# A change to a kernel

A Trainium2 kernel in Tile for eight cores. Each change is traced through the code before it is run; then its result is given, and at the end why.

## The inputs

From the reference program:

~~~python
D_MODEL = 1024
BATCH = 1
SEQ = 512
DEPTH = 2
BLOCK = 128
EPS = 1e-6
NEG = -1e30
MLA_HEADS = 8
MLA_Q_RANK = 256
MLA_KV_RANK = 128
MLA_NOPE = 64
MLA_ROPE = 32
MLA_V = 64
MLA_WIDTH = MLA_HEADS * MLA_V
ROPE_THETA = 10000.0
SWA_HEADS = 8
SWA_KV_HEADS = 2
SWA_GROUP = SWA_HEADS // SWA_KV_HEADS
SWA_HEAD_DIM = 64
SWA_WINDOW = 128
SWA_WIDTH = SWA_HEADS * SWA_HEAD_DIM
SWA_KV_WIDTH = SWA_KV_HEADS * SWA_HEAD_DIM
DIFF_HEADS = 4
DIFF_HEAD_DIM = 64
DIFF_WIDTH = DIFF_HEADS * 2 * DIFF_HEAD_DIM
REL_BUCKETS = 32
REL_MAX_DIST = 128
REL_HEADS = SWA_HEADS + DIFF_HEADS
N_BRANCH = 3
IN_SPLITS = (MLA_Q_RANK, MLA_KV_RANK, MLA_ROPE, MLA_WIDTH,
             SWA_WIDTH, SWA_KV_WIDTH, SWA_KV_WIDTH, SWA_WIDTH,
             DIFF_WIDTH, DIFF_WIDTH, DIFF_WIDTH, DIFF_WIDTH,
             N_BRANCH * D_MODEL)
IN_COLS = sum(IN_SPLITS)
kernel_name = "hybrid_mla_swa_diff_encoder"
_drawn_inputs = setup_float32
def setup_float32(seed: int = 0) -> dict:
    key = jax.random.key(0)
    ks = jax.random.split(key, 24)
    D, L = D_MODEL, DEPTH
    nrm = jax.random.normal
    f32 = jnp.float32
    return {
        "x": nrm(ks[0], (BATCH, SEQ, D), f32),
        "c": nrm(ks[1], (BATCH, D), f32),
        "w_ada": nrm(ks[2], (L, D, 3 * D), f32) * (0.5 * D ** -0.5),
        "b_ada": nrm(ks[3], (L, 3 * D), f32) * 0.01,
        "g_pre": 1.0 + 0.1 * nrm(ks[4], (L, D), f32),
        "g_post": 1.0 + 0.1 * nrm(ks[5], (L, D), f32),
        "w_in": nrm(ks[6], (L, D, IN_COLS), f32) * D ** -0.5,
        "g_q": 1.0 + 0.1 * nrm(ks[7], (L, MLA_Q_RANK), f32),
        "w_uq": nrm(ks[8], (L, MLA_Q_RANK, MLA_HEADS * (MLA_NOPE + MLA_ROPE)), f32) * MLA_Q_RANK ** -0.5,
        "g_kv": 1.0 + 0.1 * nrm(ks[9], (L, MLA_KV_RANK), f32),
        "w_ukv": nrm(ks[10], (L, MLA_KV_RANK, MLA_HEADS * (MLA_NOPE + MLA_V)), f32) * MLA_KV_RANK ** -0.5,
        "sink": nrm(ks[11], (L, SWA_HEADS), f32) * 0.5,
        "lam_q1": nrm(ks[12], (L, DIFF_HEAD_DIM), f32) * 0.1,
        "lam_k1": nrm(ks[13], (L, DIFF_HEAD_DIM), f32) * 0.1,
        "lam_q2": nrm(ks[14], (L, DIFF_HEAD_DIM), f32) * 0.1,
        "lam_k2": nrm(ks[15], (L, DIFF_HEAD_DIM), f32) * 0.1,
        "g_sub": 1.0 + 0.1 * nrm(ks[16], (L, 2 * DIFF_HEAD_DIM), f32),
        "w_o_mla": nrm(ks[17], (L, MLA_WIDTH, D), f32) * MLA_WIDTH ** -0.5,
        "w_o_swa": nrm(ks[18], (L, SWA_WIDTH, D), f32) * SWA_WIDTH ** -0.5,
        "w_o_diff": nrm(ks[19], (L, DIFF_WIDTH, D), f32) * DIFF_WIDTH ** -0.5,
        "w_out": nrm(ks[20], (L, D, D), f32) * D ** -0.5,
        "rel_bias": nrm(ks[21], (REL_BUCKETS, REL_HEADS), f32) * 0.5,
    }
def setup_float32(seed=0):
    import zlib
    import numpy as np
    out = dict(_drawn_inputs(seed))
    spreads = {}
    factors = {'b_ada': 3.018,
     'g_q': 8.0,
     'g_kv': 3.418,
     'sink': 32.763,
     'lam_q1': 3.156,
     'lam_k2': 13.18,
     'lam_q2': 2.846,
     'g_sub': 3.778,
     'rel_bias': 3.085}
    for name, (base, spread) in spreads.items():
        noise = np.random.default_rng([zlib.crc32(name.encode()), seed]).standard_normal(out[name].shape)
        drawn = base * np.exp(spread * noise) if base else spread * noise
        out[name] = __import__('jax').numpy.asarray(drawn.astype(out[name].dtype))
    for name, factor in factors.items():
        out[name] = (out[name] * factor).astype(out[name].dtype)
    return out
def setup_inputs():
    return {k: jnp.asarray(v).astype(jnp.bfloat16) for k, v in setup_float32(0).items()}
~~~

## The kernel

This version passes the check below. Parts that the changes do not touch are left out, as marked.

~~~python
import math
from contextlib import ExitStack
import ml_dtypes
import numpy as np
import concourse.bass as bass
from concourse import mybir
BF = mybir.dt.bfloat16
F32 = mybir.dt.float32
ACT = mybir.ActivationFunctionType
ALU = mybir.AluOpType
AX = mybir.AxisListType
D = 1024
S = 512
L = 2
EPS = 1e-6
NEG = -1e30
O_ZA = 416
O_QB = 928
O_KB = 1440
O_ZB = 1696
O_QC = 2208
O_KC = 2720
O_VC = 3232
O_ZC = 3744
O_G = 4256
GROUP = [list(range(8))]
def input_shard_spec():
    c = ("core_a", "core_b", "hbm")
    return {
        "w_ada": (None, None, c),
        "w_uq": (None, None, c),
        "w_ukv": (None, None, c),
        "sink": (None, c),
        "w_o_mla": (None, None, c),
        "w_o_swa": (None, None, c),
        "w_o_diff": (None, None, c),
    }
def _bucket(rel):
    nb, mx = 16, 8
    base = np.where(rel > 0, nb, 0)
    n = np.abs(rel)
    nf = np.maximum(n, 1).astype(np.float32)
    large = mx + (np.log(nf / np.float32(mx)) / np.float32(math.log(128 / mx)) * np.float32(nb - mx)).astype(np.int32)
    large = np.minimum(large, nb - 1)
    return base + np.where(n < mx, n, large)
# ... lines 46 to 69 left out
def kernel(tc, ins, outs):
# ... lines 71 to 79 left out
    d_bd = nc.dram_tensor("bias_rows", [128, 768], BF)
    d_bs = nc.dram_tensor("band_rows", [128, 512], BF)
# ... lines 82 to 88 left out
    with ExitStack() as es:
# ... lines 90 to 94 left out
        def pj_tile(shape=(128, 512)):
            return ps_pj.tile(list(shape), F32, name="pj")
        def sm_tile(shape, dt):
            return ps_sm.tile(shape, dt, name="sm")
        class Exchanges:
            def __init__(self, dsts):
                self.es = ExitStack()
                self.cc = self.es.enter_context(tc.collective(replica_groups=GROUP, shared_outs=dsts, sems=len(dsts)))
                self.left = list(self.cc.sems)
            def send(self, dst, src, pattern, kind="repeat"):
                sem = self.left.pop(0)
                inc = self.cc.remote_dma_broadcast_einops(dst, src, remote_sem=sem, **{kind: pattern})
                self.cc.wait_inc(sem, inc, acquire=[dst])
            def close(self):
                self.es.close()
        T = nc.tensor
        V = nc.vector
        A = nc.scalar
        P = nc.gpsimd
# ... lines 114 to 117 left out
        def wd(out, in_, depth=3):
            i = sd(out=out, in_=in_)
            if len(issued) >= depth:
                tc.add_manual_dep(i.ins, issued[-depth].ins.name, sync_dep, reason="pace")
            issued.append(i)
            return i
        def hold(i, after):
            tc.add_manual_dep(i.ins, after.ins.name, sync_dep, reason="pace")
        mg = [wp.tile([128, 8, 4], F32, name=f"mg{l}") for l in range(L)]
        hT1 = wp.tile([128, 2, 8, 4, 64], BF, name="hT1")
        def dests(l):
            lrG = wp.tile([128, 8, 6, 64], BF, name=f"lrG{l}", tag="lrG")
            odG = wp.tile([128, 8, 256], BF, name=f"odG{l}", tag="odG")
            oG = wp.tile([128, 8, 512], BF, name=f"oG{l}", tag="oG")
            mG = wp.tile([128, 8, 64], BF, name=f"mG{l}", tag="mG")
            return lrG, odG, oG, mG
        def opened(l, before, after, mid=()):
            t = dests(l)
            lrG, odG, oG, mG = t
            return t, Exchanges(before[:1] + [lrG[:]] + before[1:] + list(mid) + [odG[:], oG[64:128], oG[0:64, :, 0:256], oG[0:64, :, 256:512], mG[:]] + after)
        vdG = []
        dst0, xc0 = opened(0, [mg[0][:], mg[1][:]], [hT1[:, 0], hT1[:, 1]])
        cT = wp.tile([128, 8], BF, name="cT")
        A.dma_start(out=cT[:], in_=ins["c"][0, :].rearrange("(p k) -> p k", p=128))
        x_bf = wp.tile([128, 512], BF, name="x_bf")
        xall = wp.tile([128, 8, 1024], BF, name="xall", tag="wout")
        xb = [xall[:, b] for b in range(4)]
        tabc = wp.tile([33, 12], BF, name="tabc")
        V.memset(tabc[:], NEG)
        A.dma_start(out=tabc[0:32, :], in_=ins["rel_bias"][:, :])
        ident = wp.tile([128, 128], BF, name="ident")
        A.dma_start(out=ident[:], in_=d_ident[:, :])
        warm = wp.tile([1, 2], F32, name="warm")
        V.memset(warm[:], 0.0)
        A.activation(out=warm[:], in_=warm[:], func=ACT.Exp)
        wada = [None, None]
        def load_ada(l, f):
            t = wp.tile([128, 8, 384], BF, name=f"wada{l}", tag="wada")
            f(out=t[:], in_=ins["w_ada"][l].rearrange("(p k) c -> p k c", k=8))
            wada[l] = t
        stg = [wp.tile([64, 128], BF, name="stg0"), wp.tile([24, 128], BF, name="stg1")]
        def stage(i, r0, names):
            for n, m in names:
                P.dma_start(out=stg[i][r0:r0 + 2 * m, :], in_=ins[n].rearrange("l (j p) -> (l j) p", p=128))
                r0 += 2 * m
        lt = wp.tile([1, 4, 128], BF, name="lamt")
        skt = wp.tile([1, 2], BF, name="skt")
# ... lines 165 to 167 left out
        W = [dict() for _ in range(L)]
        def win(l, name, offs, n, after=None):
            t = wp.tile([128, 8, n * len(offs) if isinstance(offs, list) else n], BF, name=f"w{name}{l}", tag="wg" if name == "g" else f"w{name}{l}")
            src = ins["w_in"][l]
            offs = offs if isinstance(offs, list) else [offs]
            for i in (2, 0, 1) if name == "g" else range(len(offs)):
                off = offs[i]
                d = wd(t[:, :, n * i:n * i + n], src[:, bass.ds(off, n)].rearrange("(k p) c -> p k c", p=128))
                if after is not None:
                    hold(d, after)
                    after = None
            W[l][name] = t
        load_ada(0, sd)
        onehot = wp.tile([33, 1280], BF, name="onehot")
# ... lines 182 to 185 left out
        wlr = [wp.tile([128, 8, 672], BF, name=f"wlr{l}") for l in range(L)]
        def load_lr1(l, after=None):
            t = wlr[l]
            i = wd(t[:, :, 0:416], ins["w_in"][l][:, 0:416].rearrange("(k p) c -> p k c", p=128))
            W[l]["lr"] = t
            if after is not None:
                hold(i, after)
        def load_out(l, after):
            if l == 0:
                load_ada(1, lambda out, in_: hold(wd(out, in_), after))
                load_lr2(1)
            else:
                s = ins["w_out"][1].rearrange("(k p) c -> p k c", p=128)
                hold(wd(W[1]["wout"][:, 6:8, :], s[:, 6:8, :]), after)
        def load_mid(l, after):
            if l == 0:
                win(0, "zc", O_ZC + dh * 128, 128, after)
                own_rows()
                load_g(0)
                load_o(0)
            else:
                win(1, "zc", O_ZC + dh * 128, 128)
                load_g(1, after)
                load_o(1)
        def load_late(l, after):
            if l == 0:
                load_lr1(1, after)
                win(1, "kc", O_KC + dh * 128, 128)
                win(1, "qc", O_QC + dh * 128, 128)
                win(1, "vc", O_VC + dh * 128, 128)
        def load_lr2(l):
            return wd(wlr[l][:, :, 416:672], ins["w_in"][l][:, O_KB:O_KB + 256].rearrange("(k p) c -> p k c", p=128))
        def load_g(l, after=None):
            win(l, "g", [O_G + b * 1024 + pid * 128 for b in range(3)], 128, after)
        def load_o(l):
            w = W[l]
            wo = wp.tile([128, 8, 128], BF, name=f"woms{l}", tag="woms")
            wd(wo[0:64], ins["w_o_mla"][l].rearrange("(r p) c -> p r c", p=64))
            wd(wo[64:128], ins["w_o_swa"][l].rearrange("(r p) c -> p r c", p=64))
            wdf = wp.tile([128, 4, 128], BF, name=f"wod{l}", tag="wod")
            wd(wdf[:], ins["w_o_diff"][l].rearrange("(r p) c -> p r c", p=128))
            wt = wp.tile([128, 8, 1024], BF, name=f"wout{l}", tag="wout")
            s = ins["w_out"][l].rearrange("(k p) c -> p k c", p=128)
            for q in range(4 - l):
                wd(wt[:, 2 * q:2 * q + 2, :], s[:, 2 * q:2 * q + 2, :])
            w["woms"], w["wod"], w["wout"] = wo, wdf, wt
        ssq4 = wp.tile([128, 4, 2], F32, name="ssq4")
        V.memset(ssq4[:], 0.0)
        onesb = wp.tile([1, 128], F32, name="onesb")
        V.memset(onesb[:], 1.0)
        mm_ = [wp.tile([128, 4], F32, name=f"mm{l}") for l in range(L)]
        for m in mm_:
            V.memset(m[:], 0.0)
        lrb = wp.tile([128, 512], BF, name="lrb")
        V.memset(lrb[:], 0.0)
        mhalf = wp.tile([128, 2], F32, name="mhalf")
        V.memset(mhalf[:], -0.5)
        th = wp.tile([128, 8], F32, name="c_th")
        A.activation(out=th[:], in_=cT[:], func=ACT.Tanh, scale=0.5)
        V.tensor_scalar(out=th[:], in0=th[:], scalar1=0.5, scalar2=0.5, op0=ALU.mult, op1=ALU.add)
        cact = wp.tile([128, 8], BF, name="c_act")
        V.tensor_tensor(out=cact[:], in0=th[:], in1=cT[:], op=ALU.mult)
        def rsqrt(dst, ssq):
            pe = tp.tile([128, 1], F32, name="pe1", bufs=2)
            V.tensor_scalar(out=pe[:], in0=ssq, scalar1=EPS, scalar2=None, op0=ALU.add)
            P.tensor_tensor(out=dst, in0=pe[:], in1=mhalf[:, 0:1], op=ALU.pow)
        def pair_rsqrt2(ssq):
            pp = sm_tile([128, 1], F32)
            for c in range(2):
                mm(pp[:], lhsT=pair[:], rhs=ssq[:, c:c + 1], start=(c == 0), stop=(c == 1))
            pe = tp.tile([128, 1], F32, name="pe", bufs=2)
            V.tensor_scalar(out=pe[:], in0=pp[:], scalar1=EPS, scalar2=None, op0=ALU.add)
            r = tp.tile([128, 1], F32, name="rn", bufs=2)
            P.tensor_tensor(out=r[:], in0=pe[:], in1=mhalf[:, 0:1], op=ALU.pow)
            return r
        def transposes(xf, r, nt):
            xr = tp.tile([128, 512], BF, name="xr")
            n = 4 // nt
            pt = [sm_tile([128, n, 128], BF) for i in range(nt)]
            for j in range(4):
                if j % n == 0:
                    q = slice(128 * j, 128 * (j + n))
                    V.tensor_scalar(out=xr[:, q], in0=xf[:, q], scalar1=r[:], scalar2=None, op0=ALU.mult)
                T.transpose(pt[j // n][:, j % n, :], xr[:, 128 * j:128 * j + 128], ident[:])
            return pt
        sxx = wp.tile([128, 1], F32, name="sxx")
        st = wp.tile([128, 88], F32, name="stT")
        MOD = [None, None]
        def ada(l):
            ps = sm_tile([128, 4], F32)
            for j in range(3):
                for k in range(8):
                    mm(ps[:, j:j + 1], lhsT=wada[l][:, k, 128 * j:128 * j + 128], rhs=cact[:, k:k + 1], start=(k == 0), stop=(k == 7))
            last = V.tensor_copy(mm_[l][:, 0:3], ps[:, 0:3])
            xc0.send(mg[l][:], mm_[l][:], "R p f -> S p R f")
            return last
        def mod(l):
            md = wp.tile([128, 24], F32, name=f"mod{l}")
            V.tensor_tensor(out=md[:].rearrange("p (r j) -> p r j", j=3), in0=mg[l][:, :, 0:3],
                            in1=st[:, 24 * l:24 * l + 24].rearrange("p (r j) -> p r j", j=3), op=ALU.add)
            av = wp.tile([128, 8], F32, name=f"av{l}")
            V.scalar_tensor_tensor(out=av[:], in0=md[:, 8:16], scalar=1.0, in1=st[:, 48 + 8 * l:56 + 8 * l], op0=ALU.add, op1=ALU.mult)
            MOD[l] = (av, md)
        GG = [None, None]
        def gate_gg(l):
            av, md = MOD[l]
            gg = wp.tile([128, 8], BF, name=f"gg{l}")
            V.scalar_tensor_tensor(out=gg[:], in0=md[:, 16:24], scalar=0.25, in1=st[:, 64 + 8 * l:72 + 8 * l], op0=ALU.mult, op1=ALU.mult)
            GG[l] = gg
        def gate_rows(l):
            gg = GG[l]
            ps = pj_tile()
            for k in range(8):
                h, j = divmod(k, 4)
                mm(ps[64 * h:64 * h + 64, 128 * j:128 * j + 128], lhsT=gg[:, k:k + 1].broadcast_to([128, 64]), rhs=ident[:], start=True, stop=True)
            G = wp.tile([128, 512], F32, name=f"G{l}")
            A.copy(G[:], ps[:])
            W[l]["G"] = G
        tabb = wp.tile([33, 2, 128], BF, name="tabb")
        bv = wp.tile([128, 1280], BF, name="bv", tag="wg")
        BS = wp.tile([128, 384], BF, name="B_swa")
        BD = wp.tile([128, 2, 512], BF, name="BD")
        def bias_row(c):
            v, nk, lo, n = ((0, 32, 0, 512), (0, 32, 512, 256), (1, 33, 768, 512))[c]
            ps = pj_tile()
            mm(ps[:, 0:n], lhsT=tabb[0:nk, v, :], rhs=onehot[0:nk, lo:lo + n], start=True, stop=True)
            return A.copy(bv[:, lo:lo + n], ps[:, 0:n])
        def skewed(dst, src, w, off):
            n = dst.shape[-1]
            P.dma_start(out=dst, in_=bass.AP(src, off, [[w - 1, 128], [1, n]]))
        wuq = wp.tile([128, L, 2, 96], BF, name="wuq")
        wukv = wp.tile([128, L, 128], BF, name="wukv")
        sel = wp.tile([128, 128], BF, name="sel")
        ropet = wp.tile([128, 512], F32, name="ropet")
        V.memset(ropet[0:64, :], 1.0)
        prm = wp.tile([128, 4], F32, name="prm")
        def load_up():
            for l in range(L):
                P.dma_start(out=wuq[:, l], in_=ins["w_uq"][l].rearrange("(j p) c -> p j c", p=128))
            P.dma_start(out=wukv[:], in_=ins["w_ukv"].rearrange("l p c -> p l c"))
        def lambdas():
            pr = tp.tile([1, 2, 128], F32, name="lamp")
            P.tensor_tensor(out=pr[:], in0=lt[:, 0:4:2, :], in1=lt[:, 1:4:2, :], op=ALU.mult)
            ls = tp.tile([1, 2, 2], F32, name="lams")
            jl = tp.tile([1, 64], F32, name="lamj")
            for i in range(2):
                for l in range(L):
                    A.activation(out=jl[:], in_=pr[:, i, 64 * l:64 * l + 64], func=ACT.Copy, accum_out=ls[:, i, l:l + 1])
            ex = tp.tile([1, 2, 2], F32, name="lame")
            A.activation(out=ex[:], in_=ls[:], func=ACT.Exp)
            row = tp.tile([1, 4], F32, name="prow")
            P.tensor_tensor(out=row[:, 0:2], in0=ex[:, 1, :], in1=ex[:, 0, :], op=ALU.subtract)
# ... lines 338 to 341 left out
        def lambdas_mm(row):
            ps = sm_tile([128, 4], F32)
            mm(ps[:], lhsT=onesb[:], rhs=row[:], start=True, stop=True)
            V.tensor_copy(prm[:], ps[:])
            for l in range(L):
                W[l]["nlam"], W[l]["sink"] = prm[:, l:l + 1], prm[:, 2 + l:3 + l]
        def columns(i):
            n = (64, 24)[i]
            pst = sm_tile([128, n], BF)
            T.transpose(pst[:], stg[i][:], ident[0:n, 0:n])
            return lambda: V.tensor_copy(st[:, 64 * i:64 * i + n], pst[:])
        def fold(l):
            gs = wp.tile([128, 1], F32, name=f"gsub{l}")
            P.tensor_scalar(out=gs[:], in0=st[:, 86 + l:87 + l], scalar1=1.0 - (0.8 - 0.6 * math.exp(-0.3 * l)), scalar2=None, op0=ALU.mult)
            W[l]["gsub"] = gs
            uqs = wp.tile([128, 2, 128], BF, name=f"wuqs{l}")
            for j in range(2):
                g = st[:, 80 + 2 * l + j:81 + 2 * l + j]
                for d0, d1, s0 in ((0, 96, 0), (96, 112, 80), (112, 128, 64)):
                    P.tensor_scalar(out=uqs[:, j, d0:d1], in0=wuq[:, l, j, s0:s0 + d1 - d0], scalar1=g, scalar2=None, op0=ALU.mult)
            ukvs = wp.tile([128, 128], BF, name=f"wukvs{l}")
            P.tensor_scalar(out=ukvs[:], in0=wukv[:, l, :], scalar1=st[:, 84 + l:85 + l], scalar2=None, op0=ALU.mult)
            W[l]["uq"], W[l]["ukv"] = uqs, ukvs
        rn4 = wp.tile([128, 4], F32, name="rn4")
        pe4 = wp.tile([128, 4], F32, name="pe4")
        xr4 = [xall[:, 4 + b] for b in range(4)]
        jkA = tp.tile([128, 1024], BF, name="jkA", tag="f2a")
        jkV = tp.tile([128, 1024], BF, name="jkV", tag="f2b")
        def sq_act(b, lo, hi, s):
            A.activation(out=jkA[:, lo:hi], in_=xb[b][:, lo:hi], func=ACT.Square, scale=1.0 / 32, accum_out=ssq4[:, b, s:s + 1])
        def sq_dve(b, lo, hi, s):
            V.tensor_tensor_reduce(out=jkV[:, lo:hi], in0=xb[b][:, lo:hi], in1=xb[b][:, lo:hi], scale=1.0 / D, scalar=0.0,
                                   op0=ALU.mult, op1=ALU.add, accum_out=ssq4[:, b, s:s + 1])
        def norm4(b0):
            s = slice(b0, b0 + 2)
            V.tensor_tensor(out=pe4[:, s], in0=ssq4[:, s, 0], in1=ssq4[:, s, 1], op=ALU.add)
            V.tensor_scalar(out=pe4[:, s], in0=pe4[:, s], scalar1=EPS, scalar2=None, op0=ALU.add)
            P.tensor_tensor(out=rn4[:, s], in0=pe4[:, s], in1=mhalf[:], op=ALU.pow)
        ptx = [[None] * 8, [None] * 8]
        def xr_T(b):
            xi = V.tensor_scalar(out=xr4[b], in0=xb[b], scalar1=rn4[:, b:b + 1], scalar2=None, op0=ALU.mult)
            t, c = b // 2, 128 * (b % 2)
            if c == 0:
                for ks in ((0, 1, 2, 3), (4, 5, 6, 7)):
                    pt = ps_pj.tile([128, 4, 256], BF, name="pj")
                    for i, k in enumerate(ks):
                        ptx[t][k] = pt[:, i, :]
            for k in range(8):
                T.transpose(ptx[t][k][:, c:c + 128], xr4[b][:, 128 * k:128 * k + 128], ident[:])
            return xi
        hT0 = wp.tile([128, 2, 8, 4, 64], BF, name="hT0")
        def h_ev(t, k):
            dst = hT0[:, k // 4, 4 * t:4 * t + 4, k % 4, :]
            src = ptx[t][k].rearrange("p (r t) -> p r t", r=4)
            if k >= 4:
                A.activation(out=dst, in_=src, func=ACT.Identity, scale=av[:, k:k + 1], bias=md[:, k:k + 1])
            else:
                V.tensor_scalar(out=dst, in0=src, scalar1=av[:, k:k + 1], scalar2=md[:, k:k + 1], op0=ALU.mult, op1=ALU.add)
        last = ada(0)
        krt = wp.tile([128, 64], F32, name="krt")
        sd(out=krt[64:128, :], in_=d_krtab[bass.ds(pid * 64, 64), :])
        win(0, "kc", O_KC + dh * 128, 128, after=last)
        load_lr1(0)
        for v, c in enumerate((pidp // 2 + 8, pidp)):
            P.tensor_copy(tabb[:, v, :], tabc[:, bass.ds(c, 1)].broadcast_to([33, 128]))
        sq_act(0, 0, 1024, 0)
        sq_dve(1, 0, 1024, 0)
        norm4(0)
        cols = columns(0)
        sq_act(2, 0, 512, 0)
        sq_dve(2, 512, 1024, 1)
        sq_act(3, 0, 512, 0)
        sq_dve(3, 512, 1024, 1)
        norm4(2)
        bias_row(0)
        bias_row(1)
        P.dma_start(out=d_bd[:, :], in_=bv[:, 0:768])
        P.dma_start(out=skt[:], in_=ins["sink"].rearrange("l h -> h l"))
        stage(1, 0, (("g_post", 8), ("g_q", 2)))
        for i in range(2):
            skewed(BD[:, i, :], d_bd, 768, 255 - 128 * i)
        stage(1, 20, (("g_kv", 1), ("g_sub", 1)))
        load_up()
        xr_T(0)
        xr_T(1)
        cols()
        mod(0)
        av, md = MOD[0]
        hold(load_lr2(0), xr_T(2))
        win(0, "qc", O_QC + dh * 128, 128)
        win(0, "vc", O_VC + dh * 128, 128)
        sd(out=sel[:], in_=d_sel[bass.ds(kvg * 128, 128), :])
        xr_T(3)
        for t in range(2):
            for k in range(8):
                h_ev(t, k)
        hOwn0 = wp.tile([128, 8, 64], BF, name="hOwn0")
        V.tensor_copy(hOwn0[:].rearrange("p (a k) t -> p a k t", a=2).unsqueeze(2), hT0[:, :, bass.ds(pidv, 1), :, :])
        pair = wp.tile([128, 128], F32, name="pair")
        for h in range(2):
            r = slice(64 * h, 64 * h + 64)
            V.tensor_copy(pair[r, :].rearrange("p (a b) -> p a b", a=2), ident[r, r].unsqueeze(1).broadcast_to([64, 2, 64]))
        bias_row(2)
        P.dma_start(out=d_bs[:, :], in_=bv[:, 768:1280])
        def keep_warm(n):
            ps = pj_tile()
            for i in range(n):
                mm(ps[:], lhsT=ident[:], rhs=BD[:, 0, :], start=True, stop=True)
        def band(b):
            lo, hi = max(0, b - 1), min(4, b + 2)
            return lo, hi, lo - (b - 1)
        def layer(l, hT, hOwn, xf, exchanges):
            w = W[l]
            state = [None, None]
            def after_lr():
                state[0], state[1] = exchanges()
            first, last = l == 0, l == L - 1
            def hs(k, lo=0, hi=8):
                return hT[:, k // 4, lo:hi, k % 4, :]
            kTd = tp.tile([128, 512], BF, name="kTd")
            hH = tp.tile([128, 2, 4, 4, 64], BF, name="hH")
            def half_copy():
                for a in range(2):
                    V.tensor_copy(hH[:, a], hT[:, a, bass.ds(halfv * 4, 4), :, :])
            def do_lr():
                psa, ps = pj_tile(), pj_tile()
                for k in range(8):
                    mm(psa[0:64, 0:256], lhsT=hOwn[:, k, :], rhs=w["lr"][:, k, 0:256], start=(k == 0), stop=(k == 7))
                    mm(ps[64:128, 0:416], lhsT=hOwn[:, k, :], rhs=w["lr"][:, k, 256:672], start=(k == 0), stop=(k == 7))
                sq = tp.tile([128, 1], F32, name="lr_sq")
                jk = tp.tile([128, 256], BF, name="lr_jk")
                A.activation(out=jk[0:64, :], in_=psa[0:64, 0:256], func=ACT.Square, scale=1.0 / 16, accum_out=sq[0:64, :])
                A.activation(out=jk[64:128, 0:128], in_=ps[64:128, 0:128], func=ACT.Square, scale=math.sqrt(1.0 / 128), accum_out=sq[64:128, :])
                rr = tp.tile([128, 1], F32, name="lr_r")
                rsqrt(rr[:], sq[:])
                ka = tp.tile([128, 32], F32, name="kr_a")
                kb = tp.tile([128, 32], F32, name="kr_b")
                hi = slice(64, 128)
                A.copy(lrb[hi, 128:384], ps[hi, 160:416])
                V.tensor_tensor(out=ka[hi, :], in0=ps[hi, 128:160], in1=krt[hi, 0:32], op=ALU.mult)
                V.tensor_tensor(out=kb[hi, 0:16], in0=ps[hi, 144:160], in1=krt[hi, 32:48], op=ALU.mult)
                V.tensor_tensor(out=kb[hi, 16:32], in0=ps[hi, 128:144], in1=krt[hi, 48:64], op=ALU.mult)
                V.tensor_tensor(out=lrb[hi, 448:480], in0=ka[hi, :], in1=kb[hi, :], op=ALU.add)
                if not first:
                    after_lr()
                    half_copy()
                A.activation(out=lrb[0:64, 0:256], in_=psa[0:64, 0:256], func=ACT.Copy, scale=rr[0:64, :])
                V.tensor_scalar(out=lrb[hi, 0:128], in0=ps[hi, 0:128], scalar1=rr[hi, :], scalar2=None, op0=ALU.mult)
            def do_kc():
                ps = pj_tile()
                if first:
                    for t in range(2):
                        for k in range(8):
                            mm(ps[:, 256 * t:256 * t + 256], lhsT=w["kc"][:, k, :], rhs=hs(k, 4 * t, 4 * t + 4), start=(k == 0), stop=(k == 7))
                else:
                    for k in range(8):
                        mm(ps[:], lhsT=w["kc"][:, k, :], rhs=hs(k), start=(k == 0), stop=(k == 7))
                A.copy(kTd[:], ps[:])
            if first:
                half_copy()
                do_kc()
                do_lr()
            else:
                do_lr()
                do_kc()
            if first:
                after_lr()
            (lrG, odG, oG, mG), xc = state
            ps = pj_tile()
            for k in range(8):
                mm(ps[:, 0:256], lhsT=w["qc"][:, k, :], rhs=hH[:, k // 4, :, k % 4, :], start=(k == 0), stop=(k == 7))
            qTd = tp.tile([128, 256], BF, name="qTd")
            A.activation(out=qTd[:], in_=ps[:, 0:256], func=ACT.Copy, scale=0.125)
            SB = tp.tile([128, 2, 2, 512], F32, name="SBd", tag="SB")
            mxd = tp.tile([128, 2, 2], F32, name="mxd")
            nmd = tp.tile([128, 2, 2], F32, name="nmd")
            den = tp.tile([128, 2, 2], F32, name="dend")
            def diff_scores(i):
                sc = [pj_tile(), pj_tile()]
                for c in range(2):
                    r = slice(64 * c, 64 * c + 64)
                    mm(sc[c][:], lhsT=qTd[r, 128 * i:128 * i + 128], rhs=kTd[r, :], start=True, stop=True)
                return sc
            def diff_exp(i, sc):
                for c in range(2):
                    V.tensor_tensor_reduce(out=SB[:, i, c, :], in0=sc[c][:], in1=BD[:, i, :], scale=1.0, scalar=-3.0e38,
                                           op0=ALU.add, op1=ALU.max, accum_out=mxd[:, i, c:c + 1])
                V.tensor_scalar(out=nmd[:, i, :], in0=mxd[:, i, :], scalar1=-1.0, scalar2=None, op0=ALU.mult)
                for c in (1, 0):
                    A.activation(out=SB[:, i, c, :], in_=SB[:, i, c, :], func=ACT.Exp, bias=nmd[:, i, c:c + 1], accum_out=den[:, i, c:c + 1])
            ATs = [None, None]
            rdd = tp.tile([128, 2, 2], F32, name="rdd")
            def diff_combine(i):
                V.reciprocal(rdd[:, i, :], den[:, i, :])
                s = tp.tile([128, 1], F32, name="sd", bufs=2)
                V.tensor_scalar(out=s[:], in0=rdd[:, i, 1:2], scalar1=w["nlam"], scalar2=den[:, i, 0:1], op0=ALU.mult, op1=ALU.mult)
                a = tp.tile([128, 512], BF, name="ad", bufs=2)
                V.scalar_tensor_tensor(out=a[:], in0=SB[:, i, 1, :], scalar=s[:], in1=SB[:, i, 0, :], op0=ALU.mult, op1=ALU.add)
                return a
            def diff_T(i, a):
                pt = sm_tile([128, 4, 128], BF)
                for kt in range(4):
                    T.transpose(pt[:, kt, :], a[:, 128 * kt:128 * kt + 128], ident[:])
                at = tp.tile([128, 4, 128], BF, name="adT", bufs=2)
                A.copy(at[:], pt[:])
                ATs[i] = at
            psv = pj_tile()
            def vd_mm(i):
                for k in range(8):
                    for h in range(2):
                        src = hT if first else hH
                        mm(psv[64 * h:64 * h + 64, 128 * i:128 * i + 128], lhsT=src[:, k // 4, 2 * i + h, k % 4, :], rhs=w["vc"][:, k, :],
                           start=(k == 0), stop=(k == 7))
            if first:
                vd_mm(0)
            pt = sm_tile([128, 6, 64], BF)
            for j in range(2):
                T.transpose(pt[:, 2 * j:2 * j + 2, :].rearrange("p s t -> p (s t)"), lrb[:, 128 * j:128 * j + 128], ident[:])
            for j in range(2, 4):
                T.transpose(pt[:, 2 + j, :], lrb[64:128, 128 * j:128 * j + 128], ident[64:128, 64:128])
            lrT = tp.tile([128, 6, 64], BF, name="lrT", bufs=2)
            load_mid(l, V.tensor_copy(lrT[:], pt[:]))
            xc.send(lrG[:].rearrange("p r s t -> p r (s t)"), lrT[:].rearrange("p s t -> p (s t)"), "R p f -> S p R f")
            if first:
                row = lambdas()
            else:
                vd_mm(0)
            sc = diff_scores(0)
            sc1 = diff_scores(1)
            diff_exp(0, sc)
            for i in range(1, 4 if first else 2):
                vd_mm(i)
            vd = tp.tile([128, 4, 128], BF, name="vd")
            if first:
                diff_exp(1, sc1)
                A.copy(vd[:], psv[:].rearrange("p (i c) -> p i c", i=4))
            else:
                vdh = tp.tile([128, 256], BF, name="vdh")
                A.copy(vdh[:], psv[:, 0:256])
                xc.send(vdG[0], vdh[:], "R p f -> S p R f")
            ps = pj_tile()
            for k in range(8):
                for h in range(2):
                    mm(ps[64 * h:64 * h + 64, 0:256], lhsT=w["qb"][:, k, :], rhs=hs(k, 4 * h, 4 * h + 4), start=(k == 0), stop=(k == 7))
            if first:
                lambdas_mm(row)
                skewed(BS[:], d_bs, 512, 127)
                columns(1)()
                fold(0)
            q2 = tp.tile([128, 256], BF, name="q2")
            if not first:
                A.activation(out=q2[:], in_=ps[:, 0:256], func=ACT.Copy, scale=0.125)
                diff_exp(1, sc1)
            a0 = diff_combine(0)
            if first:
                V.tensor_scalar(out=q2[:], in0=ps[:, 0:256], scalar1=0.125, scalar2=None, op0=ALU.mult)
            a1 = diff_combine(1)
            ps = pj_tile()
            for k in range(8):
                mm(ps[:], lhsT=w["z"][:, k, :], rhs=hs(k), start=(k == 0), stop=(k == 7))
            szT = tp.tile([128, 512], BF, name="szT")
            t = tp.tile([128, 512], F32, name="zt", tag="f2a")
            A.activation(out=t[:], in_=ps[:], func=ACT.Tanh, scale=0.5)
            V.scalar_tensor_tensor(out=szT[:], in0=t[:], scalar=1.0, in1=ps[:], op0=ALU.add, op1=ALU.mult)
            ps = pj_tile()
            for k in range(8):
                mm(ps[:, 0:256], lhsT=w["zc"][:, k, :], rhs=hH[:, k // 4, :, k % 4, :], start=(k == 0), stop=(k == 7))
            t2 = tp.tile([128, 256], F32, name="zt2")
            A.activation(out=t2[:], in_=ps[:, 0:256], func=ACT.Tanh, scale=0.5)
            szc = tp.tile([128, 256], F32, name="szc")
            V.scalar_tensor_tensor(out=szc[:], in0=t2[:], scalar=1.0, in1=ps[:, 0:256], op0=ALU.add, op1=ALU.mult)
            gt = tp.tile([128, 3, 512], BF, name="gt")
            def gate_mm(b, h, ps):
                if h == 0:
                    ps = pj_tile()
                for k in range(4 * h, 4 * h + 4):
                    mm(ps[:], lhsT=w["g"][:, k, 128 * b:128 * b + 128], rhs=hs(k), start=(k == 0), stop=(k == 7))
                return ps
            def gate_ev(b, ps):
                A.activation(out=gt[:, b, :], in_=ps[:], func=ACT.Tanh, scale=0.5)
            def gate(b):
                ps = gate_mm(b, 0, None)
                gate_mm(b, 1, ps)
                gate_ev(b, ps)
            kTm = tp.tile([128, 512], BF, name="kTm")
            for r in (64, 96):
                P.tensor_copy(kTm[r:r + 32, :].rearrange("p (r t) -> p r t", r=8), lrG[64:96, :, 5, :])
            if not first:
                P.tensor_copy(vd[:].rearrange("p (r i) c -> p r (i c)", r=2), vdG[0][:, bass.ds(pidp // 2 * 2, 2), :])
            ps = pj_tile()
            mm(ps[:], lhsT=sel[:], rhs=lrG[:, :, 3, :], start=True, stop=True)
            kT2 = tp.tile([128, 512], BF, name="kT2")
            A.copy(kT2[:], ps[:])
            psq = pj_tile()
            for j in range(2):
                mm(psq[:], lhsT=w["uq"][:, j, :], rhs=lrG[:, :, 2 * j, :], start=(j == 0), stop=(j == 1))
            diff_T(0, a0)
            SBs = tp.tile([128, 4, 384], F32, name="SBs", tag="SB")
            mxs = tp.tile([128, 4], F32, name="mxs")
            nms = tp.tile([128, 4], F32, name="nms")
            dens = tp.tile([128, 4], F32, name="dens")
            es_ = tp.tile([128, 4], F32, name="es")
            pts = tp.tile([128, 4, 384], BF, name="pts")
            def swa_scores(u):
                sc = [pj_tile(), pj_tile()]
                for h in range(2):
                    b = 2 * h + u
                    lo, hi, o = band(b)
                    r = slice(64 * h, 64 * h + 64)
                    mm(sc[h][:, 0:128 * (hi - lo)], lhsT=q2[r, 128 * u:128 * u + 128], rhs=kT2[r, 128 * lo:128 * hi], start=True, stop=True)
                return sc
            def swa_max(u, sc):
                for h in range(2):
                    b = 2 * h + u
                    lo, hi, o = band(b)
                    n = 128 * (hi - lo)
                    V.tensor_tensor_reduce(out=SBs[:, b, 0:n], in0=sc[h][:, 0:n], in1=BS[:, 128 * o:128 * o + n], scale=1.0, scalar=-3.0e38,
                                           op0=ALU.add, op1=ALU.max, accum_out=mxs[:, b:b + 1])
                V.tensor_scalar(out=nms[:, u::2], in0=mxs[:, u::2], scalar1=w["sink"], scalar2=-1.0, op0=ALU.max, op1=ALU.mult)
            def swa_exp(u):
                for h in range(2):
                    b = 2 * h + u
                    lo, hi, o = band(b)
                    n = 128 * (hi - lo)
                    A.activation(out=pts[:, b, 0:n], in_=SBs[:, b, 0:n], func=ACT.Exp, bias=nms[:, b:b + 1], accum_out=dens[:, b:b + 1])
            s0 = swa_scores(0)
            ps = pj_tile()
            mm(ps[0:64, :], lhsT=w["ukv"][:, 0:64], rhs=lrG[:, :, 1, :], start=True, stop=True)
            A.copy(kTm[0:64, :], ps[0:64, :])
            qTm = tp.tile([128, 512], BF, name="qTm")
            V.tensor_tensor(out=qTm[:], in0=psq[:], in1=ropet[:], op=ALU.mult)
            diff_T(1, a1)
            swa_max(0, s0)
            s1 = swa_scores(1)
            ps = pj_tile()
            for i in range(4):
                for c, slot, rhs in ((0, 4, sel[:, 0:64]), (256, 1, w["ukv"][:, 64:128])):
                    for h in range(2):
                        mm(ps[64 * h:64 * h + 64, c + 64 * i:c + 64 * i + 64], lhsT=lrG[:, 2 * i + h, slot, :], rhs=rhs, start=True, stop=True)
            vsm = tp.tile([128, 8, 64], BF, name="vsm")
            A.copy(vsm[:].rearrange("p i c -> p (i c)"), ps[:])
            swa_exp(0)
            swa_max(1, s1)
            swa_exp(1)
            A.activation(out=es_[:], in_=nms[:], func=ACT.Exp, bias=w["sink"])
            msc = 96.0 ** -0.5
            nmm = tp.tile([128, 4], F32, name="nmm")
            denm = tp.tile([128, 4], F32, name="denm")
            ptm = tp.tile([128, 4, 512], BF, name="ptm")
            scm = [pj_tile() for b in range(4)]
            for b in range(4):
                mm(scm[b][:], lhsT=qTm[:, 128 * b:128 * b + 128], rhs=kTm[:], start=True, stop=True)
            def mla_softmax(b):
                nm_ = tp.tile([128, 1], F32, name="nm_raw", bufs=2)
                V.tensor_reduce(out=nm_[:], in_=scm[b][:], axis=AX.X, op=ALU.max, negate=True)
                V.tensor_scalar(out=nmm[:, b:b + 1], in0=nm_[:], scalar1=msc, scalar2=None, op0=ALU.mult)
                A.activation(out=ptm[:, b, :], in_=scm[b][:], func=ACT.Exp, scale=msc, bias=nmm[:, b:b + 1], accum_out=denm[:, b:b + 1])
            odn = tp.tile([128, 2, 128], BF, name="odn")
            pod = pj_tile()
            for i in range(2):
                for kt in range(4):
                    mm(pod[:, 128 * i:128 * i + 128], lhsT=ATs[i][:, kt, :], rhs=vd[:, kt, :], start=(kt == 0), stop=(kt == 3))
            osq = tp.tile([128, 2], F32, name="od_sq")
            orc = tp.tile([128, 2], F32, name="od_rc")
            V.tensor_scalar(out=orc[:], in0=rdd[:, :, 0], scalar1=math.sqrt(1.0 / 128), scalar2=None, op0=ALU.mult)
            mla_softmax(0)
            mla_softmax(1)
            for i in range(2):
                jk = tp.tile([128, 128], BF, name="od_j", bufs=2)
                A.activation(out=jk[:], in_=pod[:, 128 * i:128 * i + 128], func=ACT.Square, scale=orc[:, i:i + 1], accum_out=osq[:, i:i + 1])
            mla_softmax(2)
            mla_softmax(3)
            gate(2)
            oms = tp.tile([128, 4, 128], BF, name="oms")
            oT = tp.tile([128, 512], BF, name="oT", bufs=2)
            po2 = pj_tile()
            pos, pom = po2[:, 0:256], po2[:, 256:512]
            def swa_T(b2):
                pt = sm_tile([128, 5, 128], BF)
                n = 0
                for b in (2 * b2, 2 * b2 + 1):
                    lo, hi, o = band(b)
                    for kt in range(lo, hi):
                        T.transpose(pt[:, n, :], pts[:, b, 128 * (kt - lo):128 * (kt - lo) + 128], ident[:])
                        n += 1
                at = tp.tile([128, 5, 128], BF, name="psT", bufs=2)
                V.tensor_copy(at[:], pt[:])
                return at
            def swa_pv(b2, at):
                n = 0
                for b in (2 * b2, 2 * b2 + 1):
                    lo, hi, o = band(b)
                    for kt in range(lo, hi):
                        mm(pos[:, 64 * b:64 * b + 64], lhsT=at[:, n, :], rhs=vsm[:, kt, :], start=(kt == lo), stop=(kt == hi - 1))
                        n += 1
            def mla_T(b):
                pt = sm_tile([128, 4, 128], BF)
                for kt in range(4):
                    T.transpose(pt[:, kt, :], ptm[:, b, 128 * kt:128 * kt + 128], ident[:])
                at = tp.tile([128, 4, 128], BF, name="pmT", bufs=2)
                (A.copy if b == 2 else V.tensor_copy)(at[:], pt[:])
                return at
            def mla_pv(b, at):
                for kt in range(4):
                    mm(pom[:, 64 * b:64 * b + 64], lhsT=at[:, kt, :], rhs=vsm[:, 4 + kt, :], start=(kt == 0), stop=(kt == 3))
            def o_norm(h, po, rc, b0, b1):
                V.tensor_tensor(out=oms[:, b0:b1, 64 * h:64 * h + 64], in0=po[:, 64 * b0:64 * b1].rearrange("p (b c) -> p b c", b=b1 - b0),
                                in1=rc[:, b0:b1].unsqueeze(2).broadcast_to([128, b1 - b0, 64]), op=ALU.mult)
            def o_T(h, b0, b1):
                r = slice(64 * h, 64 * h + 64)
                q = slice(128 * b0, 128 * b1)
                pt = ps_pj.tile([128, 8, 128], BF, name="pj")
                for b in range(b0, b1):
                    T.transpose(pt[r, b, :], oms[:, b, r], ident[:])
                i = V.tensor_tensor(out=oT[r, q], in0=pt[r, b0:b1, :].rearrange("p b q -> p (b q)"), in1=szT[r, q], op=ALU.mult)
                xc.send(oG[r, :, q], oT[r, q], "R p f -> S p R f")
                return i
            as0, as1 = swa_T(0), swa_T(1)
            oe = tp.tile([128, 2], F32, name="od_e")
            V.tensor_scalar(out=oe[:], in0=osq[:], scalar1=EPS, scalar2=None, op0=ALU.add)
            orr = tp.tile([128, 2], F32, name="od_r")
            P.tensor_tensor(out=orr[:], in0=oe[:], in1=mhalf[:], op=ALU.pow)
            P.tensor_tensor(out=orr[:], in0=orr[:], in1=rdd[:, :, 0], op=ALU.mult)
            g0 = gate_mm(0, 0, None)
            am0, am1 = mla_T(0), mla_T(1)
            gate_mm(0, 1, g0)
            V.tensor_tensor(out=dens[:], in0=dens[:], in1=es_[:], op=ALU.add)
            rcs = tp.tile([128, 4], F32, name="rcs")
            V.reciprocal(rcs[:], dens[:])
            for i in range(2):
                V.tensor_scalar(out=odn[:, i, :], in0=pod[:, 128 * i:128 * i + 128], scalar1=orr[:, i:i + 1], scalar2=None, op0=ALU.mult)
            swa_pv(0, as0)
            swa_pv(1, as1)
            mla_pv(0, am0)
            mla_pv(1, am1)
            pt = ps_pj.tile([128, 8, 128], BF, name="pj")
            for i in range(2):
                T.transpose(pt[:, i, :], odn[:, i, :], ident[:])
            odT = tp.tile([128, 256], BF, name="odT", bufs=2)
            V.scalar_tensor_tensor(out=odT[:], in0=pt[:, 0:2, :].rearrange("p b q -> p (b q)"), scalar=w["gsub"][:], in1=szc[:], op0=ALU.mult, op1=ALU.mult)
            xc.send(odG[:], odT[:], "R p f -> S p R f")
            rcm = tp.tile([128, 4], F32, name="rcm")
            V.reciprocal(rcm[:], denm[:])
            o_norm(1, pos, rcs, 0, 4)
            o_norm(0, pom, rcm, 0, 2)
            am0, am1 = mla_T(2), mla_T(3)
            g1 = gate_mm(1, 0, None)
            o_T(1, 0, 4)
            mla_pv(2, am0)
            mla_pv(3, am1)
            o_norm(0, pom, rcm, 2, 4)
            o_T(0, 0, 2)
            gate_ev(0, g0)
            gate_mm(1, 1, g1)
            load_out(l, o_T(0, 2, 4))
            gate_ev(1, g1)
            if first:
                fold(1)
                junk0 = tp.tile([128, 512], BF, name="junk")
                ssq0 = tp.tile([128, 1], F32, name="ssq0")
                V.tensor_tensor_reduce(out=junk0[:], in0=x_bf[:], in1=x_bf[:], scale=1.0 / D, scalar=0.0, op0=ALU.mult, op1=ALU.add, accum_out=ssq0[:])
            gate_gg(l)
            pc = pj_tile()
            for h in range(4):
                mm(pc[:], lhsT=w["wod"][:, h, :], rhs=odG[:, 2 * h:2 * h + 2, :], start=(h == 0), stop=(h == 3))
            mc = tp.tile([128, 512], BF, name="mc")
            V.scalar_tensor_tensor(out=mc[:], in0=gt[:, 2, :], scalar=1.0, in1=pc[:], op0=ALU.add, op1=ALU.mult)
            if first:
                pp = sm_tile([128, 1], F32)
                mm(pp[:], lhsT=pair[:], rhs=ssq0[:], start=True, stop=True)
# ... lines 812 to 814 left out
            mT = tp.tile([128, 8, 64], BF, name="mT", bufs=2)
            ma = tp.tile([128, 512], BF, name="ma")
            mb = tp.tile([128, 512], BF, name="mb")
# ... lines 818 to 826 left out
            for h in range(2):
                q = slice(256 * h, 256 * h + 256)
                mm(psum[h][:, 0:256], lhsT=ident[:], rhs=ma[:, q], start=False, stop=False)
                mm(psum[h][:, 0:256], lhsT=ident[:], rhs=mb[:, q], start=False, stop=True)
                mt = A.copy(mT[:, 4 * h:4 * h + 4, :].rearrange("p s t -> p (s t)"), psum[h][:, 0:256])
            load_late(l, mt)
            xc.send(mG[:], mT[:], "R p S t -> S p R t", kind="rearrange")
            if first:
                ada(1)
            keep_warm(4 if first else 6)
            junk = tp.tile([128, 512], BF, name="junk")
            ssq = tp.tile([128, 2], F32, name="ssq", bufs=2)
            u = tp.tile([128, 512], F32, name="u", tag="f2b")
            s2 = tp.tile([128, 2, 2], F32, name="s2")
            xu = tp.tile([128, 512], BF, name="xu")
            py = [pj_tile(), pj_tile()]
            C = [slice(256 * c, 256 * c + 256) for c in range(2)]
            for c in range(2):
                for k in range(8):
                    for h in range(2):
                        mm(py[c][64 * h:64 * h + 64, 0:256], lhsT=mG[:, k, :], rhs=w["wout"][:, k, 512 * h + 256 * c:512 * h + 256 * c + 256],
                           start=(k == 0), stop=(k == 7))
                A.activation(out=junk[:, C[c]], in_=py[c][:, 0:256], func=ACT.Square, scale=1.0 / 128, accum_out=ssq[:, c:c + 1])
                V.tensor_tensor(out=u[:, C[c]], in0=py[c][:, 0:256], in1=w["G"][:, C[c]], op=ALU.mult)
                if c == 0 and not last:
                    V.tensor_tensor_reduce(out=xu[:, C[c]], in0=u[:, C[c]], in1=xf[:, C[c]], scale=2.0 / D, scalar=0.0,
                                           op0=ALU.mult, op1=ALU.add, accum_out=s2[:, 0, c:c + 1])
            r = pair_rsqrt2(ssq)
            if last:
                return u, r, xc
            for c in range(2):
                A.activation(out=junk[:, C[c]], in_=u[:, C[c]], func=ACT.Square, scale=1.0 / 32, accum_out=s2[:, 1, c:c + 1])
            V.tensor_tensor_reduce(out=xu[:, C[1]], in0=u[:, C[1]], in1=xf[:, C[1]], scale=2.0 / D, scalar=0.0,
                                   op0=ALU.mult, op1=ALU.add, accum_out=s2[:, 0, 1:2])
            mod(1)
# ... lines 862 to 864 left out
            ta = tp.tile([128, 2], F32, name="ta")
# ... lines 866 to 868 left out
            r2 = tp.tile([128, 1], F32, name="r2")
            P.tensor_tensor(out=r2[:], in0=ta[:, 0:1], in1=mhalf[:, 0:1], op=ALU.pow)
            x1 = wp.tile([128, 512], F32, name="x1")
            V.scalar_tensor_tensor(out=x1[:], in0=u[:], scalar=r[:], in1=xf[:], op0=ALU.mult, op1=ALU.add)
            return u, r2, x1
        def own_rows():
            sd(out=ropet[64:128, :], in_=d_tab[64:128, :])
            for h in range(2):
                sd(out=x_bf[64 * h:64 * h + 64, :], in_=ins["x"][0, bass.ds(pid * 64, 64), 512 * h:512 * h + 512])
# ... lines 878 to 882 left out
        hOwn1 = wp.tile([128, 8, 64], BF, name="hOwn1")
        for k in range(8):
# ... lines 885 to 888 left out
            else:
                last = A.activation(out=hOwn1[:, k, :], in_=src, func=ACT.Identity, scale=av[:, k:k + 1], bias=md[:, k:k + 1])
            if j == 3:
                xc0.send(hT1[:, h].rearrange("p r k t -> p r (k t)"), hOwn1[:, 4 * h:4 * h + 4, :].rearrange("p k t -> p (k t)"), "R p f -> S p R f")
        win(1, "qb", O_QB + pid * 64, 64, last)
        win(1, "z", [O_ZA + pid * 64, O_ZB + pid * 64], 64)
        xG = wp.tile([128, 2, 8, 256], BF, name="xG", tag="t8a")
        def next_exchanges():
            xc0.close()
            vdG.append(xG[:, 0])
            return opened(1, [], [xG[:, 0], xG[:, 1]], [xG[:, 0]])
        u, r, xc1 = layer(1, hT1, hOwn1, x1, next_exchanges)
        x2 = wp.tile([128, 2, 256], BF, name="x2")
        for c in range(2):
            q = slice(256 * c, 256 * c + 256)
            V.scalar_tensor_tensor(out=x2[:, c, :], in0=u[:, q], scalar=r[:], in1=x1[:, q], op0=ALU.mult, op1=ALU.add)
            xc1.send(xG[:, c], x2[:, c, :], "R p f -> S p R f")
        for c in range(2):
            for h in range(2):
# ... lines 908 to 911 left out
~~~

## The check

Each version is built for the chip and then run in the instruction-level simulator with its race detector on. The run must end, and the outputs must be finite and agree with the reference within bounds. A version can fail by a data race, a semaphore race, a deadlock, NaN or inf, wrong values, a read of memory that it has not written, or a refusal by the build. The simulator fills memory that was never written with NaN and refuses most reads of bytes that still belong to an earlier tile. Tile gives a tile its slot at its first write; tiles of one tag take their slots in the order in which the code first writes them, while other ready work may be reordered; a deadlock over slots is found when the kernel is built.

## Change 1, to the kernel above

~~~diff
--- before.py
+++ after.py
@@ -577,7 +577,7 @@
                 A.copy(vd[:], psv[:].rearrange("p (i c) -> p i c", i=4))
             else:
                 vdh = tp.tile([128, 256], BF, name="vdh")
-                A.copy(vdh[:], psv[:, 0:256])
+                P.tensor_copy(vdh[:], psv[:, 0:256])
                 xc.send(vdG[0], vdh[:], "R p f -> S p R f")
             ps = pj_tile()
             for k in range(8):
~~~

### Trace

1. The diff has one hunk, in the `else` branch (layer 1 only) after the `vd_mm` loop. `A.copy(vdh[:], psv[:, 0:256])` becomes `P.tensor_copy(vdh[:], psv[:, 0:256])`. The destination `vdh` is a `[128, 256]` BF tile of pool `tp`; the source is columns 0 to 255 of `psv`. No shape, tag, semaphore count or index changes; only the issuing engine changes, from ScalarE to GpSimd.

2. Where does `psv` live? `psv = pj_tile()`, and `pj_tile` returns `ps_pj.tile(list(shape), F32, name="pj")` with shape `(128, 512)`. The line that creates `ps_pj` is among those left out. Its memory space follows from use: `mm(psv[64 * h:64 * h + 64, 128 * i:128 * i + 128], ...)` writes it by matmul, and the Trainium skill's PSUM page states that TensorE has no SBUF write port and writes PSUM only. `psv` is therefore in PSUM: 512 fp32 values are 2048 bytes per partition, exactly one bank.

3. Is the branch reached? `first = l == 0`; `layer(1, hT1, hOwn1, x1, next_exchanges)` is called, so `first` is False for l = 1 and the `else` is traced once. In layer 0 the path `A.copy(vd[:], psv[:]...)` is untouched. The changed instruction is thus emitted exactly once, unconditionally, with one PSUM input and one SBUF output.

4. Data flow around it in layer 1: `vd_mm(0)` then `vd_mm(1)` (range(1, 2)). For i = 0, h = 0 the write is partitions 0 to 63, columns 0 to 127; h = 1 is partitions 64 to 127, same columns; i = 1 takes columns 128 to 255. Sixteen matmuls per i, starting at k = 0 and stopping at k = 7. All of columns 0 to 255 on 128 partitions are written before the copy in program order, so the values read are defined. Tile would derive the wait on the last matmul from the tile access. No unwritten read arises here.

5. Ordering towards the send: `xc.send(vdG[0], vdh[:], "R p f -> S p R f")` reads `vdh`, which the copy still writes under the same name. The dependency is tracked by tile, whichever engine writes. Each send pops one semaphore from `self.left`; the number and order of sends are unchanged, so the pairing of layer 1 semaphores with `[xG[:, 0]]` in the `mid`-less `before`/`after` lists is not moved by this hunk. That suspicion closes on the unchanged `sem = self.left.pop(0)`.

6. Correction to step 5: the layer 1 call is `opened(1, [], [xG[:, 0], xG[:, 1]], [xG[:, 0]])`, so `mid` is `[xG[:, 0]]`, placed right after `lrG`. The order lrG, vdG[0], odG and so on matches the sends; the conclusion stands.

7. Is the operand legal for GpSimd? The Trainium skill's PSUM page says that GpSimd can neither read nor write PSUM, and that an instruction of that engine with a PSUM operand fails the compiler back end's verifier. Here `in_` is `psv[:, 0:256]`, fp32 in PSUM by step 2, and the engine is fixed by `P = nc.gpsimd`; the call names that engine explicitly, so no engine picker such as `nc.any` can route it elsewhere.

8. Does any other Pool instruction in the printed code take PSUM, which would contradict this? `P.tensor_copy(kTm[r:r + 32, :]...)` reads `lrG` (wp). `P.tensor_copy(vd[:]...)` reads `vdG[0]`, which is `xG`. `P.tensor_tensor` in `rsqrt` reads `pe`, after `V.tensor_scalar` has brought the value over; `pair_rsqrt2` first moves `pp` out through `V.tensor_scalar` into `pe`. In `fold`, `P.tensor_scalar` reads `st`, filled by `V.tensor_copy(st[...], pst[:])`. Every PSUM evacuation printed is on A or V. No counterexample appears.

9. Remaining places: dtype cast fp32 to BF in a copy is not at issue on its own, and `vdh` keeps its 512 bytes per partition, so space does not change. The slot lifetime of `psv` would merely end at the Pool read. None of these offers an earlier failure than a check on the instruction itself.

10. Weighing: races, semaphores and deadlock close on steps 4 to 6. The one certain fault is the PSUM source of a GpSimd instruction, present on every schedule and seen when the kernel is built for the chip, before any simulated run. The forecast is a refusal by the build.

Verdict before the run: the build refuses it (chance of passing: 2 in 100).

### Result

The version was refused by the build.

~~~text
ValueError: I-1250 (InstTensorCopy): ins[0], tensor 'pj_1178', is in PSUM, which the Pool engine (nc.gpsimd) cannot read or write, and the compiler refuses it. Issue this instruction on nc.vector or nc.scalar, or give it a tensor in SBUF
~~~

## Why change 1 failed

Another version passed the same check. Against the failing version:

~~~diff
--- before.py
+++ after.py
@@ -577,8 +577,6 @@
                 A.copy(vd[:], psv[:].rearrange("p (i c) -> p i c", i=4))
             else:
                 vdh = tp.tile([128, 256], BF, name="vdh")
-                P.tensor_copy(vdh[:], psv[:, 0:256])
-                xc.send(vdG[0], vdh[:], "R p f -> S p R f")
             ps = pj_tile()
             for k in range(8):
                 for h in range(2):
@@ -590,11 +588,11 @@
                 fold(0)
             q2 = tp.tile([128, 256], BF, name="q2")
             if not first:
-                A.activation(out=q2[:], in_=ps[:, 0:256], func=ACT.Copy, scale=0.125)
                 diff_exp(1, sc1)
+                A.copy(vdh[:], psv[:, 0:256])
+                xc.send(vdG[0], vdh[:], "R p f -> S p R f")
             a0 = diff_combine(0)
-            if first:
-                V.tensor_scalar(out=q2[:], in0=ps[:, 0:256], scalar1=0.125, scalar2=None, op0=ALU.mult)
+            V.tensor_scalar(out=q2[:], in0=ps[:, 0:256], scalar1=0.125, scalar2=None, op0=ALU.mult)
             a1 = diff_combine(1)
             ps = pj_tile()
             for k in range(8):
~~~

The build stops on `P.tensor_copy(vdh[:], psv[:, 0:256])`. `P` is `nc.gpsimd`, so the instruction is fixed to the Pool engine. Its input `psv` comes from `pj_tile()`, which returns a `[128, 512]` F32 tile of `ps_pj`; the matmuls in `vd_mm` write that tile, and TensorE can write only PSUM. The message confirms the placement: for the `InstTensorCopy`, `ins[0]`, tensor `'pj_1178'`, "is in PSUM, which the Pool engine (nc.gpsimd) cannot read or write". It names the tile after the `name="pj"` that `pj_tile` gives it and not as `psv`; the changed line is the only printed Pool copy whose source is a `pj` tile.

The deciding rule is stated by the message and by the Trainium skill's page on PSUM alike: GpSimd has no PSUM access, and an instruction of that engine with a PSUM operand is refused. Order, values and semaphores play no part, since the refusal concerns the instruction alone.

The repair drops the Pool copy and evacuates the same columns with `A.copy(vdh[:], psv[:, 0:256])`, on ScalarE, which may read PSUM. That cures the fault. The passing kernel before the change used that same ScalarE copy.

On a chip. The build refuses this version, so no program exists and nothing reaches a chip.

The trace in hindsight. Step 7 decided it, resting on step 2, which placed `psv` in PSUM from its matmul writer although the line that creates `ps_pj` is left out; the message settles that placement. Step 8's survey agrees with the printed Pool instructions.

Step 5 is false where it speaks of "the `mid`-less `before`/`after` lists": the layer 1 call passes `[xG[:, 0], xG[:, 1]]` as `after` and `[xG[:, 0]]` as `mid`. Step 6 corrects this, and its order of lrG, vdG[0], odG holds.

The counts recompute: 512 fp32 values are 2048 bytes, each `vd_mm(i)` issues 8 times 2, that is 16 matmuls, and `vdh` takes 512 bytes per partition.

To carry over. When an instruction is moved to `nc.gpsimd`, trace each operand to its pool or to the engine that writes it: a tile written by matmul is in PSUM, which Pool can neither read nor write.
